# A change to a kernel

A Trainium2 kernel in raw Bass. Each change is traced through the code before it is run; then its result is given, and at the end why.

## The inputs

From the reference program:

~~~python
D_MODEL = 1024
BATCH = 1
SEQ = 1024
DEPTH = 2
DEC_BATCH = 8
DEC_SEQ = 4
PAST_LEN = 8192
PAGE_SIZE = 128
N_MIXERS = 2
BRANCH = D_MODEL
HEAD_DIM = 128
N_HEADS = BRANCH // HEAD_DIM
HEAD_DK = HEAD_DIM
HEAD_DV = HEAD_DIM
CONV_W = 3
HGRN_CHUNK = 64
N_CONV_LAYERS = (DEPTH + 1) // 2
N_HGRN_LAYERS = DEPTH // 2
RMS_EPS = 1e-6
LOG_F_FLOOR = -20.0
kernel_name = "hybrid_shortconv_hgrn2_decode_step"
_drawn_inputs = setup_inputs
def setup_inputs(seed: int = 0) -> dict:
    key = jax.random.key(seed)
    ks = jax.random.split(key, 11)
    E = BRANCH
    return {
        "x_prompt": jax.random.normal(ks[0], (BATCH, SEQ, D_MODEL), jnp.float32),
        "x_sample": jax.random.normal(ks[1], (DEC_BATCH, DEC_SEQ, D_MODEL), jnp.float32),
        "state_conv": jax.random.normal(ks[2], (N_CONV_LAYERS, DEC_BATCH, CONV_W - 1, E), jnp.float32),
        "state_hgrn": 0.5 * jax.random.normal(ks[3], (N_HGRN_LAYERS, DEC_BATCH, N_HEADS, HEAD_DK, HEAD_DV), jnp.float32),
        "norm_pre": 1.0 + 0.05 * jax.random.normal(ks[4], (DEPTH, D_MODEL), jnp.float32),
        "w_in": jax.random.normal(ks[5], (DEPTH, D_MODEL, 4 * E), jnp.float32) * D_MODEL ** -0.5,
        "conv_w": jax.random.normal(ks[6], (N_CONV_LAYERS, CONV_W, E), jnp.float32) * CONV_W ** -0.5,
        "hgrn_lb_logits": 0.5 * jax.random.normal(ks[7], (N_HGRN_LAYERS, E), jnp.float32),
        "hgrn_onorm": 1.0 + 0.05 * jax.random.normal(ks[8], (N_HGRN_LAYERS, HEAD_DV), jnp.float32),
        "w_out": jax.random.normal(ks[9], (DEPTH, E, D_MODEL), jnp.float32) * E ** -0.5,
        "norm_post": 1.0 + 0.05 * jax.random.normal(ks[10], (DEPTH, D_MODEL), jnp.float32),
    }
def setup_inputs(seed=0):
    import zlib
    import numpy as np
    out = dict(_drawn_inputs(seed))
    spreads = {}
    factors = {}
    for name, (base, spread) in spreads.items():
        noise = np.random.default_rng([zlib.crc32(name.encode()), seed]).standard_normal(out[name].shape)
        drawn = base * np.exp(spread * noise) if base else spread * noise
        out[name] = __import__('jax').numpy.asarray(drawn.astype(out[name].dtype))
    for name, factor in factors.items():
        out[name] = (out[name] * factor).astype(out[name].dtype)
    return out
~~~

## The kernel

This version passes the check below. Parts that the changes do not touch are left out, as marked.

~~~python
from contextlib import ExitStack
import concourse.bass as bass
from concourse import mybir
F32 = mybir.dt.float32
F32R = mybir.dt.float32r
U8 = mybir.dt.uint8
ALU = mybir.AluOpType
ACT = mybir.ActivationFunctionType
AX = mybir.AxisListType
P = 128
HP = P // 2
D = 1024
KT = D // P
NP = 1024
NB, NS = 8, 4
NSAMP = NB * NS
T = NP + NSAMP
CH = T // 3
NCH = 3
CK = NP // P
EPS = 1e-6
# ... lines 22 to 27 stand in the diff
HALF = D // 2
HT, QT = T // 2, T // 4
NQ = 4
KH = KT // 2
PRODUCTS = ("m1", "m2", "m6", "m7", "m5", "m4", "m3")
ORDER2 = (4, 0, 5, 1, 6, 2, 8, 3, 7)
PARTS = 4
class Events:
    def __init__(self, sem, names):
        self.sem, self.names = sem, list(names)
        self.index = {n: k for k, n in enumerate(self.names)}
        self.cursor = 0
    def now(self, name):
        assert self.names[self.cursor % len(self.names)] == name, (name, self.names[self.cursor % len(self.names)])
        self.cursor += 1
        return self.sem
    def many(self, *names):
        for n in names:
            self.now(n)
        return self.sem, len(names)
    def at(self, round_, name):
        return round_ * len(self.names) + self.index[name] + 1
def build(nc, x_prompt, x_sample, state_conv, state_hgrn, norm_pre, w_in, conv_w, lb_logits, onorm,
          w_out, norm_post, y_prompt, y_sample, conv_p, conv_s, hgrn_p, hgrn_s):
    ctx = ExitStack()
    with ctx:
        def sb(name, shape, dt=F32):
            return ctx.enter_context(nc.sbuf_tensor(name, shape, dt))
        def sem(name):
            return ctx.enter_context(nc.semaphore(name))
# ... lines 58 to 74 left out
        B_OP = {"m1": operand(reg_a, 0), "m2": operand(reg_a, 1), "m6": operand(reg_a, 2), "m7": operand(reg_a, 3),
# ... lines 76 to 83 left out
        ident = sb("ident", [P, P])
        cst = sb("cst", [P, 65])
        PRE, POST, CW, LBL, ONRM = 0, 2 * KT, 4 * KT, 7 * KT, 8 * KT
        lb = sb("lb", [P, 2, KT])
        eps = sb("eps", [P, 1])
# ... lines 89 to 92 left out
        small = sb("small", [P, 48])
# ... lines 94 to 112 left out
        UL = 2 + NP
# ... lines 114 to 116 left out
        c_gate = pl.take(T)
# ... lines 118 to 137 left out
        r_am = pl.take(CK * P)
        r_kt = pl.take((CK + 1) * P)
        r_K = pl.take(T)
        r_Q, r_f, r_q, r_kr, r_vr, r_g = [pl.take(T) for _ in range(6)]
        r_vt = pl.take((CK + 1) * P)
        r_s = pl.take(CK * P)
        assert pl.at <= ARENA
# ... lines 145 to 153 stand in the diff
        kv_stk = nc.alloc_sbuf_tensor_at("kv_stacked", [P, (CK + 1) * P], F32R, offset=arena_at + 4 * CK * P)
        r_as = sb("r_as", [NSAMP, NSAMP])
# ... lines 156 to 161 stand in the diff
        o_n = [rows_at((3 + i) * D) for i in range(2)]
        o_t = rows_at(5 * D + 224 + T)
        o_g = rows_at(8 * T + 64)
        o_tr = [rows_at(8 * T + 64 + (1 + i) * D) for i in range(2)]
        assert 8 * T + 64 + 3 * D <= ARENA
        y_smp = [rows_at(5 * D), o_tr[0]]
        STAGE_AT = (5 * D + 224 + T + D, 8 * T + 64 + 2 * D)
        stage = [nc.alloc_sbuf_tensor_at(f"sample_stage{i}", [P, 2 * KT * NSAMP], F32R, offset=arena_at + 4 * at)
                 for i, at in enumerate(STAGE_AT)]
        def o_part(i, half):
            rows = (wraw[:, 0].rearrange("p k c -> p (k c)"), wraw[:, 1].rearrange("p k c -> p (k c)"), r_q, r_vr)[i]
            return rows[:, half * HALF:(half + 1) * HALF]
        bank = [ctx.enter_context(nc.psum_tensor(f"bank{i}", [P, 512], F32)) for i in range(8)]
        x1_dram = nc.dram_tensor("x1_scratch", (T, D), F32, kind="Internal").ap()
# ... lines 176 to 181 left out
        pool_ev = Events(sem("pool_ev"), ["id0", "id"] + [f"m{m}{s}" for m in MASKED for s in "abc"]
                         + [f"b{g}{s}" for g in range(3) for s in "abc"]
                         + ["d0", "d1", "d2", "e0", "e1", "e2", "qb0", "as0"])
        S_AN = Events(sem("start_act_norm"), ["sq", "sd"])
        S_AT = Events(sem("start_act_split"), ["hi"])
        S_DN = Events(sem("start_dve_norm"), ["rs", "xn"])
        S_DT = Events(sem("start_dve_split"), ["ta", "tb"])
        S_LO = Events(sem("start_dve_lo"), ["lo"])
        T_DVE = Events(sem("sums_dve"), ["t1", "t3", "t2", "l7", "l6", "l5", "t4", "l4"])
        T_ACT = Events(sem("sums_act"), ["h5", "h7", "h6", "h4"])
        S_PE = Events(sem("start_pe"), ["ta", "tb"])
        eps_set = sem("eps_set")
        K_PE, K_DVE, K_ACT = sem("const_pe"), sem("const_dve"), sem("const_act")
        F_ACT = Events(sem("first_act"), [f"g{q}" for q in range(NQ)])
        F_DVE = Events(sem("first_dve"), ["st", "cw", "a0", "a1", "a2", "last", "o"])
        W_HI = Events(sem("block_hi"), PRODUCTS)
        W_LO = Events(sem("block_lo"), ["s3", "s1", "m1", "m2", "s2", "s4", "m6", "m7", "m5", "m4", "m3"])
        M_PE = Events(sem("block_product"), [f"{m}{q}" for m in PRODUCTS for q in range(2)])
        C_ACT = Events(sem("conv_act"), [f"{s}{side}{q}" for side in "ab" for s in ("m1", "u2", "m7") for q in range(2)]
                       + ["g1", "g0"])
        PAIR = [f"c{x}{{}}{q}" for x in ("11", "22", "21") for q in range(2)]
        C_DVE = Events(sem("conv_dve"), [n.format("a") for n in PAIR] + ["u0", "u10", "u11", "st", "cw", "a0", "a1", "a2", "last"]
                       + [n.format("b") for n in PAIR[0:2]] + ["acc0"] + [n.format("b") for n in PAIR[2:]])
        O_DVE = Events(sem("conv_out_dve"), ["acc10", "acc11", "oz", "o"])
# ... lines 206 to 208 left out
        A_PO = Events(sem("out_act"), ["s0", "s1", "sd1", "sq", "sd2"])
        V_PO = Events(sem("out_dve"), ["t0", "ms", "t1", "rs", "x1", "rs2", "xn"])
        P_TR = Events(sem("turn_pe"), ["ta", "tb"])
        V_TR = Events(sem("turn_dve"), ["ga", "gb", "lo"])
        A_TR = Events(sem("turn_act"), ["hi"])
        A_P2 = Events(sem("out2_act"), ["s0", "s1", "sd1"])
        V_P2 = Events(sem("out2_dve"), ["t0", "ms", "t1", "rs", "x"])
        first_half_x = sem("first_half_x")
        S_ACT = Events(sem("sample_low_act"), ["l0", "l1"])
        S_STG = Events(sem("sample_stage_act"), ["hi", "lo"])
# ... lines 219 to 231 stand in the diff
        s0_in, s0_out, sp_out = sem("s0_in"), sem("s0_out"), sem("sp_out")
        g_in = sem("norm_post_in")
        xr_in = [sem(f"residual_in{i}") for i in range(3)]
        stored = [sem(f"rows_stored{i}") for i in range(3)]
# ... lines 236 to 253 left out
        def rows_of(i):
            return P if i < CK else NSAMP
# ... lines 256 to 258 left out
        def _(sp):
# ... lines 260 to 270 left out
            sp.dma_start(st_vec[ONRM:ONRM + 1, :], onorm).then_inc(vec_in, 16)
            sp.dma_start(st_row[0:2 * NB, :], state_conv[0].rearrange("b w c -> (b w) c")).then_inc(cst_in, 16)
# ... lines 273 to 419 left out
        def _(pe):
# ... lines 421 to 610 left out
            for i in range(3, TT):
                pe.wait_ge(V_PO.sem, V_PO.at(i - 3, "t1"))
                for k in range(KT):
# ... lines 614 to 617 left out
                    elif i == TT - 1 and k < 2:
                        mm.then_inc(w_used, 1)
                    if (i, k) in TURN:
                        turn_rows(TURN[i, k])
            h1, o1 = planes(reg_a), planes(reg_b)
            def tokens(c, n=P):
                return slice(c * P, c * P + n)
            def level(h, m):
# ... lines 626 to 633 stand in the diff
                        at, rows = i * HP, slice(i % 2 * HP, (i % 2 + 1) * HP)
                        rhs = r_Q[:, at:at + HP].rearrange("p (b two r) -> p b two r", two=2, r=m)[:, :, 1, :]
                        mm = nc.tensor.matmul(b[rows, i * HP // 2:(i + 1) * HP // 2].rearrange("p (b r) -> p b r", r=m),
                                              r_K[:, at:at + HP], rhs, start=True, stop=True)
                mm.then_inc(PR.now(f"L{m}"), 1)
            def turn_output(h):
# ... lines 640 to 647 stand in the diff
                        turn_output(last)
                elif s == 1:
                    for c in range(NCH):
                        pe.wait_ge(bank_free[c], emptied(bank_use(NW2) + 2 + 4 * h))
                    if last is not None:
                        pe.wait_ge(o_rdy, last + 1)
                    pe.wait_ge(VR.sem, VR.at(h, "v3"))
                    for c in range(CK):
                        nc.tensor.transpose(bank[5 + c // 4][:, tokens(c % 4)], r_vr[:, tokens(c)], ident[:, :])
                    nc.tensor.transpose(bank[7][0:STK, 128:256], r_vt[:, CK * P:CK * P + STK], ident[:, :]).then_inc(PR.now("vt"), 1)
                elif s == 3:
                    pe.wait_ge(VR.sem, VR.at(h, "vs"))
                    for i in range(2 * CK):
                        at, rows = i * HP, slice(i % 2 * HP, (i % 2 + 1) * HP)
                        nc.tensor.matmul(bank[3 + i // CK][rows, i % CK * HP:(i % CK + 1) * HP], r_K[:, at:at + HP],
                                         r_Q[:, at:at + HP], start=True, stop=True)
                    nc.tensor.matmul(bank[7][0:NSAMP, 0:NSAMP], r_K[:, NP:], r_Q[:, NP:], start=True,
                                     stop=True).then_inc(PR.now("dg"), 1)
                elif s == 5:
                    pe.wait_ge(VR.sem, VR.at(h, "k3c"))
                    nc.tensor.transpose(bank[7][0:STK, 0:P], k_stk[:, 0:STK], ident[:, :]).then_inc(PR.now("kst"), 1)
                    level(h, 8)
                elif s == 6:
                    pe.wait_ge(VR.sem, VR.at(h, "w8"))
                    level(h, 16)
# ... lines 673 to 689 stand in the diff
                elif s == 7:
                    pe.wait_ge(VR.sem, VR.at(h, "w32"))
                    level(h, 64)
                elif s == 8:
                    pe.wait_ge(VR.sem, VR.at(h, "w64"))
                    for c in range(CK):
                        mm = nc.tensor.transpose(bank[5 + c // 4][:, tokens(c % 4)], r_K[:, tokens(c)], ident[:, :])
                    mm.then_inc(PR.now("kt"), 1)
                elif s == 9:
                    pe.wait_ge(AR.sem, AR.at(h, "kt"))
                    for c in range(CK):
                        mm = nc.tensor.matmul(bank[5 + c // 4][:, tokens(c % 4)], r_kt[:, tokens(c)], r_vt[:, tokens(c)],
                                              start=True, stop=True)
                    mm.then_inc(PR.now("u"), 1)
                elif s == 10:
                    pe.wait_ge(VR.sem, VR.at(h, f"s{CK - 1}"))
                    for c in range(CK):
                        dst = bank[3 + c // 4][:, tokens(c % 4)]
                        mm = nc.tensor.matmul(dst, r_am[:, tokens(c)], r_vt[:, tokens(c)], start=True, stop=(c == 0))
                        if c:
                            mm = nc.tensor.matmul(dst, r_Q[:, tokens(c)], r_s[:, tokens(c - 1)], start=False, stop=True)
                        if c % 4 == 3:
                            mm.then_inc(PR.now(f"o{c // 4}"), 1)
# ... lines 713 to 757 left out
            for s in range(12):
                if s < 2:
                    runs[s]()
                if s == 4:
                    pe.wait_ge(AR.sem, AR.at(KT - 1, "vt"))
# ... lines 763 to 800 left out
        def _(act):
            A = nc.scalar.activation
# ... lines 803 to 806 left out
            def normalise(i):
# ... lines 808 to 811 left out
                A(reg_b[0:r, 0:D], st_x[i % 3][0:r, :], ACT.Square,
                  accum_out=small[0:r, i:i + 1]).then_inc(S_AN.now("sq"), 1)
                act.wait_ge(S_AN.sem, S_AN.at(i, "sq"))
                A(small[0:r, 16 + i:17 + i], small[0:r, i:i + 1], ACT.Sqrt, bias=eps[0:r, :],
                  scale=1.0 / D).then_inc(S_AN.now("sd"), 1)
# ... lines 817 to 821 left out
            def token_hi(q):
                act.wait_ge(S_DT.sem, S_DT.at((2, 4, 6, 8)[q], "tb"))
                for kk in range(2):
                    ins = A(B_OP[(("m1", "m4"), ("m2", "m3"))[kk][q // 2]][0][:, :, q % 2 * QT:(q % 2 + 1) * QT],
                            h_raw[:, kk * KH:(kk + 1) * KH, q * QT:(q + 1) * QT], ACT.Copy)
                ins.then_inc(S_AT.now("hi"), 1)
            us = c_u[:, UL:].rearrange("p (b s) -> p b s", b=NB)
            def first_v(q):
# ... lines 830 to 832 left out
                ins = A(c_u[:, 2 + a:2 + e], bank[b][:, 0:e - a], ACT.Copy)
                if q == NQ - 1:
                    ins = A(us[:, :, 2:], bank[b][:, e - a:QT].rearrange("p (b s) -> p b s", b=NB), ACT.Copy)
# ... lines 836 to 980 left out
            def root(n, src, dst, r, scale=1.0 / D):
                return A(small[0:r, col(n, dst):col(n, dst) + 1], small[0:r, col(n, src):col(n, src) + 1], ACT.Sqrt,
                         bias=eps[0:r, :], scale=scale)
            def stage_sample(layer):
                for i, src in enumerate(planes((reg_a, reg_b)[layer])):
                    A(stage[layer][:, :].rearrange("p (k s t) -> p k s t", k=KT, s=2)[:, :, i], src[:, :, NP:],
                      ACT.Copy).then_inc(S_STG.now(("hi", "lo")[i]), 1)
            def sample_low(layer, b):
                for half in range(2):
                    A(y_smp[layer][0:NSAMP, half * HALF:(half + 1) * HALF], bank[b + half][NSAMP:2 * NSAMP, :],
                      ACT.Copy).then_inc(S_ACT.now(f"l{half}"), 1)
# ... lines 992 to 1003 left out
            def turned_hi(i):
                r = rows_of(i)
                act.wait_ge(V_TR.sem, V_TR.at(i, "gb"))
                A(planes(reg_a)[0][:, :, i * P:i * P + r], o_tr[i % 2].rearrange("p (k t) -> p k t", k=KT)[:, :, 0:r],
                  ACT.Copy).then_inc(A_TR.now("hi"), 1)
            def evac(kind, c, done, h):
# ... lines 1010 to 1016 left out
                elif kind == "z":
                    A(r_g[:, cols], src, ACT.Sigmoid).then_inc(z_sig, 1)
                elif kind == "v":
                    A(r_vr[:, cols], src, ACT.Copy).then_inc(bank_free[c], 1)
                else:
                    A(r_f[:, cols], src, ACT.Sigmoid)
                    A(r_kr[:, cols], src, ACT.Sigmoid, scale=-1.0).then_inc(bank_free[c], 1)
# ... lines 1024 to 1027 left out
            for i in range(TT):
                r = rows_of(i)
                act.wait_ge(V_PO.sem, V_PO.at(i, "ms"))
                root(i, "ms", "sd", r).then_inc(A_PO.now("sd1"), 1)
# ... lines 1032 to 1049 left out
            def turn_hi(h):
                act.wait_ge(o_rdy, h + 1)
                A(reg_b[:, bass.ds(h * 2 * T, T)], r_o, ACT.Copy).then_inc(o_hi, 1)
            states = r_s.rearrange("p (b v) -> p b v", b=NB)
            def rec(h, s, last):
                if s == 0:
                    if last is not None:
                        act.wait_ge(ot_done, last + 1)
                    act.wait_ge(VR.sem, VR.at(h, "tt"))
                    gates = r_f.rearrange("p (b n) -> p b n", n=B8)
                    two = r_tt[:, :].rearrange("p (b n) -> p b n", n=B4)
                    for dst, n, src in ((r_gk, 2, gates[:, :, 3]), (r_gk, 1, two[:, :, 1]),
                                        (r_gq, 4, gates[:, :, 4]), (r_gq, 5, two[:, :, 2])):
                        ins = A(dst.rearrange("p (b n) -> p b n", n=B8)[:, :, n], src, ACT.Copy)
                    ins.then_inc(AR.now("gc"), 1)
                elif s == 1:
# ... lines 1066 to 1070 left out
                    act.wait_ge(PR.sem, PR.at(h, "vt"))
                    A(v_stk[0:STK, :], bank[7][0:STK, P:2 * P], ACT.Copy).then_inc(AR.now("vh"), 1)
                    for half in range(2):
                        ins = A(r_vt[:, half * 512:(half + 1) * 512], bank[5 + half][:, :], ACT.Copy)
                    ins.then_inc(AR.now("vt"), 1)
                    if last is not None:
                        turn_hi(last)
                elif s == 5:
                    act.wait_ge(PR.sem, PR.at(h, "kst"))
                    act.wait_ge(pool_rec, h + 1)
# ... lines 1081 to 1090 stand in the diff
                elif s == 8:
                    act.wait_ge(PR.sem, PR.at(h, "kt"))
                    for half in range(2):
                        ins = A(r_kt[:, half * 512:(half + 1) * 512], bank[5 + half][:, :], ACT.Copy)
                    ins.then_inc(AR.now("kt"), 1)
                elif s == 10:
                    act.wait_ge(PR.sem, PR.at(h, "o1"))
# ... lines 1098 to 1106 stand in the diff
            for n, (i, c) in enumerate(FIRST):
                if n == 6:
                    for k in range(3):
                        act.wait_ge(stored[k], 48)
                    act.wait_ge(V_TR.sem, V_TR.at(TT - 1, "lo"))
# ... lines 1112 to 1127 left out
            def move_parts(first, last):
                for n in range(first, last):
                    act.wait_ge(part_done, n + 1)
                    A(o_part(n // 2, n % 2), bank[n % 3][:, :], ACT.Copy).then_inc(part_moved, 1)
# ... lines 1132 to 1136 left out
            A(r_f, r_f, ACT.Identity, bias=lbh[:, 0:1], scale=lbh[:, 1:2]).then_inc(E_ACT.now("fa"), 1)
            A(r_K, r_kr, ACT.Identity, scale=lbh[:, 1:2]).then_inc(E_ACT.now("k"), 1)
            A(r_Q, r_q, ACT.Copy).then_inc(E_ACT.now("qc"), 1)
            split_hi(0, NW3 // 2 + 1, G_OUT2 - 3)
            for s in range(12):
                rec(KT - 1, s, KT - 2)
                if s == 1:
                    for c in range(NCH):
                        act.wait_ge(proj_done, G_OUT2 - 3 + c + 1)
                        A(r_g[:, c * CH:(c + 1) * CH], bank[c][:, 0:CH], ACT.Silu).then_inc(bank_free[c], 1)
# ... lines 1147 to 1176 left out
            for n in range(TT):
# ... lines 1178 to 1182 left out
                root(n, "ms", "sd", r).then_inc(A_P2.now("sd1"), 1)
        @block.vector
        def _(dve):
# ... lines 1186 to 1190 left out
            V.memset(eps[:, :], EPS).then_inc(eps_set, 1)
            dve.wait_ge(K_PE, 1)
            V.tensor_copy(cst[:, :], bank[7][:, 0:65]).then_inc(K_DVE, 1)
# ... lines 1194 to 1196 left out
            V.tensor_tensor(st_lb[:, 0], cst[:, LBL:LBL + KT], cst[:, LBL:LBL + KT], ALU.subtract).then_inc(K_DVE, 1)
            def normalise(i):
                r = P if i < 8 else NSAMP
                dve.wait_ge(S_AN.sem, S_AN.at(i, "sd"))
                V.reciprocal(small[0:r, 32 + i:33 + i], small[0:r, 16 + i:17 + i]).then_inc(S_DN.now("rs"), 1)
                dve.wait_ge(S_DN.sem, S_DN.at(i, "rs"))
# ... lines 1203 to 1206 left out
            def token_lo(q):
                dve.wait_ge(S_AT.sem, S_AT.at(q, "hi"))
                cols = slice(q % 2 * QT, (q % 2 + 1) * QT)
                for kk in range(2):
                    op = B_OP[(("m1", "m4"), ("m2", "m3"))[kk][q // 2]]
                    ins = V.tensor_tensor(op[1][:, :, cols], h_raw[:, kk * KH:(kk + 1) * KH, q * QT:(q + 1) * QT],
                                          op[0][:, :, cols].bitcast(F32), ALU.subtract)
                ins.then_inc(S_LO.now("lo"), 1)
            us = c_u[:, UL:].rearrange("p (b s) -> p b s", b=NB)
            accs = c_acc[:, NP:].rearrange("p (b s) -> p b s", b=NB)
            def first_u(q):
# ... lines 1218 to 1221 left out
                ins = V.tensor_tensor(c_u[:, 2 + a:2 + e], c_u[:, 2 + a:2 + e], bank[b][:, 0:e - a], ALU.mult)
                if q == NQ - 1:
                    ins = V.tensor_tensor(us[:, :, 2:], us[:, :, 2:], bank[b][:, e - a:QT].rearrange("p (b s) -> p b s", b=NB),
# ... lines 1225 to 1262 left out
            def taps(j, ev, round_):
                V.tensor_copy(us[:, :, 0:2], c_st[:, bass.ds(j * 2 * NB, 2 * NB)]
                              .rearrange("p (b w) -> p b w", b=NB)).then_inc(ev.now("st"), 1)
                for w in range(3):
                    ins = V.tensor_copy(c_w[:, w:w + 1], cst[:, bass.ds(j + CW + w * KT, 1)])
# ... lines 1268 to 1285 left out
            def block_sums(p, *names):
                for name in names:
                    if name == "s3":
                        dve.wait_ge(w_in_s[0], 16 * p + 48)
                        dve.wait_ge(w_in_s[1], 16 * p + 48)
                        ins = V.tensor_tensor(S3, A11, A21, ALU.subtract)
                    elif name == "s1":
                        dve.wait_ge(W_LO.sem, W_LO.at(p, "s3"))
                        ins = V.tensor_tensor(A21, A21, A22, ALU.add)
                    elif name == "s2":
                        dve.wait_ge(W_LO.sem, W_LO.at(p, "m2"))
                        ins = V.tensor_tensor(A11, A21, A11, ALU.subtract)
                    else:
                        dve.wait_ge(W_LO.sem, W_LO.at(p, "s2"))
                        ins = V.tensor_tensor(A12, A12, A11, ALU.subtract)
# ... lines 1301 to 1372 left out
            def conv_pair(j, side, first=False, last=False):
# ... lines 1374 to 1384 left out
                else:
                    for q in range(2):
# ... lines 1387 to 1389 left out
                        ins = V.tensor_tensor(c_u[:, 2 + a:2 + e], bk[:, 0:e - a], c_gate[:, a:e], ALU.mult)
                        if q:
                            ins = V.tensor_tensor(us[:, :, 2:], bk[:, e - a:QT].rearrange("p (b s) -> p b s", b=NB),
# ... lines 1393 to 1440 left out
            def sample_sum(layer, b):
                for half in range(2):
                    own = y_smp[layer][0:NSAMP, half * HALF:(half + 1) * HALF]
                    dve.wait_ge(S_ACT.sem, S_ACT.at(layer, f"l{half}"))
                    V.tensor_tensor(own, own, bank[b + half][0:NSAMP, :], ALU.add).then_inc(S_SUM.now(f"y{half}"), 1)
                return [y_smp[layer][:, half * HALF:(half + 1) * HALF] for half in range(2)]
            def scaled_y(n, r, V_ev, A_ev, sources, x_ready, split=False):
# ... lines 1448 to 1455 left out
                V.reciprocal(col(n, "rs", r), col(n, "sd", r)).then_inc(V_ev.now("rs"), 1)
                dve.wait_ge(V_ev.sem, V_ev.at(n, "rs"))
                dve.wait_ge(xr_in[n % 3], x_ready)
                if split:
                    V.scalar_tensor_tensor(o_x[n % 3][0:r, 0:HALF], o_t[0:r, 0:HALF], col(n, "rs", r), o_x[n % 3][0:r, 0:HALF],
                                           ALU.mult, ALU.add).then_inc(first_half_x, 1)
                part = slice(HALF if split else 0, D)
                return V.scalar_tensor_tensor(o_x[n % 3][0:r, part], o_t[0:r, part], col(n, "rs", r), o_x[n % 3][0:r, part],
                                              ALU.mult, ALU.add)
            def turned(i):
                r = rows_of(i)
                dst = o_tr[i % 2].rearrange("p (k t) -> p k t", k=KT)
# ... lines 1468 to 1470 left out
                for half, (name, g_name) in enumerate((("ta", "ga"), ("tb", "gb"))):
                    dve.wait_ge(P_TR.sem, P_TR.at(i, name))
                    src = bank[6 + half][:, :].rearrange("p (k t) -> p k t", k=4)[:, :, 0:r]
                    first = PRE + KT + 4 * half
                    g = cst[:, first:first + 4].unsqueeze(2).broadcast_to([P, 4, r])
                    V.tensor_tensor(dst[:, 4 * half:4 * half + 4, 0:r], src, g, ALU.mult).then_inc(V_TR.now(g_name), 1)
# ... lines 1477 to 1485 left out
            for i in range(TT):
# ... lines 1487 to 1499 left out
                V.reciprocal(col(i, "rs2", r), col(i, "sd2", r)).then_inc(V_PO.now("rs2"), 1)
# ... lines 1501 to 1509 left out
            def pairs(ap, m):
                v = ap.rearrange("p (b two r) -> p b two r", two=2, r=m)
                return v[:, :, 0, :], v[:, :, 1, :]
            def level(h, m):
                dve.wait_ge(VR.sem, VR.at(h, f"u{m // 2}"))
                dve.wait_ge(PR.sem, PR.at(h, f"L{m}"))
                nb = NP // (2 * m)
                kl, _ = pairs(r_K[:, 0:NP], m)
                _, qr = pairs(r_Q[:, 0:NP], m)
                tt = r_tt[:, 0:NP // 2].rearrange("p (b two r) -> p b two r", two=2, r=m // 2)[:, :, :, 0]
                tl, tr = tt[:, :, 0], tt[:, :, 1]
# ... lines 1521 to 1527 stand in the diff
                        ins = V.tensor_copy(dst, b[0:m, :].rearrange("p (c t) -> p c t", c=CK)[:, :, i * m:(i + 1) * m])
                else:
                    dst = r_am.rearrange("p (c b two r) -> p c b two r", c=CK, two=2, r=m)[:, :, :, 1, :]
                    shape = [P, CK, 64 // m, m]
                    mask = masks[m][:, :].rearrange("p (b r) -> p b r", r=m)
                    ins = V.copy_predicated(dst, mask.unsqueeze(1).broadcast_to(shape),
                                            b[:, :].rearrange("p (c b r) -> p c b r", c=CK, r=m))
                ins.then_inc(VR.now(f"c{m}"), 1)
# ... lines 1536 to 1539 left out
            def prepare(h, final=False):
# ... lines 1541 to 1543 left out
                V.tensor_copy(r_vt[:, CK * P:CK * P + STK].rearrange("p (g t) -> p g t", g=3),
                              r_vr[:, NP:].unsqueeze(1).broadcast_to([P, 3, NSAMP])).then_inc(VR.now("v3"), 1)
                if final:
                    dve.wait_ge(E_ACT.sem, E_ACT.at(0, "fa"))
                else:
                    V.tensor_copy(r_Q, r_q).then_inc(VR.now("qc"), 1)
                    dve.wait_ge(VR.sem, VR.at(h, "lb"))
                    V.tensor_scalar(r_K, r_kr, lbh[:, 1:2], None, ALU.mult).then_inc(VR.now("k"), 1)
                    V.tensor_scalar(r_f, r_f, lbh[:, 1:2], lbh[:, 0:1], ALU.mult, ALU.add).then_inc(VR.now("fa"), 1)
                    dve.wait_ge(VR.sem, VR.at(h, "fa"))
                V.tensor_scalar(r_f, r_f, F_FLOOR, None, ALU.max).then_inc(*VR.many(*(("qc", "k", "fa", "f") if final else ("f",))))
                dve.wait_ge(VR.sem, VR.at(h, "f"))
                V.tensor_tensor(r_tt[:, :], every(r_f, 2, 0), every(r_f, 2, 1), ALU.mult).then_inc(VR.now("tt"), 1)
            def gate(h):
                dve.wait_ge(ot_done, h + 1)
                for a, b, src in ((0, 512, bank[5][:, :]), (512, NP, bank[6][:, :]), (NP, T, bank[7][:, 256:256 + NSAMP])):
                    ins = V.scalar_tensor_tensor(r_o[:, a:b], src, cst[:, ONRM:ONRM + 1], r_g[:, a:b], ALU.mult, ALU.mult)
                ins.then_inc(o_rdy, 1)
            def turn_lo(h):
                dve.wait_ge(o_hi, h + 1)
                V.tensor_tensor(reg_b[:, bass.ds(h * 2 * T + T, T)], r_o, reg_b[:, bass.ds(h * 2 * T, T)].bitcast(F32),
                                ALU.subtract).then_inc(o_lo, 1)
            def rec(h, s, last, final=False):
                f1, f2, f5, f6, f7 = [every(r_f, B8, i) for i in (1, 2, 5, 6, 7)]
                t1, t2, t3 = [every(r_tt[:, :], B4, i) for i in (1, 2, 3)]
                gk, gq = [[every(g, B8, i) for i in range(B8)] for g in (r_gk, r_gq)]
                if s == 0:
# ... lines 1571 to 1579 left out
                    V.reciprocal(gk[7], gq[7])
                    V.reciprocal(gq[0], gk[0]).then_inc(VR.now("ri"), 1)
# ... lines 1582 to 1589 left out
                elif s == 1:
                    dve.wait_ge(VR.sem, VR.at(h, "i1"))
                    dve.wait_ge(AR.sem, AR.at(h, "gc"))
                    dve.wait_ge(pool_one, h + 1)
                    V.tensor_tensor(r_kq, r_kq, arena[:, 0:2 * T], ALU.mult).then_inc(VR.now("kq"), 1)
                    dve.wait_ge(PR.sem, PR.at(h, "vt"))
                    dve.wait_ge(AR.sem, AR.at(h, "vh"))
                    third = slice(2 * NSAMP, 3 * NSAMP)
                    V.tensor_tensor(v_stk[third, :], bank[7][third, P:2 * P], v_stk[third, :].bitcast(F32),
                                    ALU.subtract).then_inc(VR.now("vl"), 1)
                    V.tensor_copy(r_vt[0:NSAMP, CK * P:], bank[7][0:NSAMP, P:2 * P]).then_inc(VR.now("vs"), 1)
                    if last is not None and not final:
                        turn_lo(last)
                elif s == 3:
                    dve.wait_ge(PR.sem, PR.at(h, "dg"))
# ... lines 1605 to 1607 left out
                    for half in range(2):
                        ins = V.copy_predicated(r_am[:, half * 512:(half + 1) * 512].rearrange("p (c t) -> p c t", c=4),
                                                mask8[:, :].unsqueeze(1).broadcast_to([P, 4, P]),
                                                bank[3 + half][:, :].rearrange("p (c t) -> p c t", c=4))
                    ins.then_inc(VR.now("am"), 1)
                    V.copy_predicated(r_as[:, :], mask4[:, :], bank[7][0:NSAMP, 0:NSAMP]).then_inc(VR.now("as"), 1)
                    dve.wait_ge(VR.sem, VR.at(h, "u2"))
                    quads = every(r_tt[:, :], 2, 0)
                    for i, ap in enumerate((r_Q, r_K)):
                        whole = ap[:, 0:NP].rearrange("p (b n) -> p b n", n=B8)
                        V.tensor_tensor(whole, whole, every(quads[:, 0:NP // B4], 2, i).unsqueeze(2)
                                        .broadcast_to([P, NP // B8, B8]), ALU.mult)
                        own = ap[:, NP:].rearrange("p (b two n) -> p b two n", two=2, n=B4)[:, :, i]
                        ins = V.tensor_tensor(own, own, every(quads[:, NP // B4:], 2, i).unsqueeze(2)
                                              .broadcast_to([P, NB // 2, B4]), ALU.mult)
                    ins.then_inc(VR.now("w4"), 1)
# ... lines 1624 to 1630 stand in the diff
                                  r_K[:, NP:].unsqueeze(1).broadcast_to([P, 3, NSAMP])).then_inc(VR.now("k3c"), 1)
                elif 5 <= s <= 6:
                    if s == 5:
                        dve.wait_ge(AR.sem, AR.at(h, "kts"))
                        second = slice(NSAMP, 2 * NSAMP)
# ... lines 1636 to 1638 left out
                elif s == 7:
                    level(h, 32)
                    dve.wait_ge(PR.sem, PR.at(h, "us"))
                    dve.wait_ge(VR.sem, VR.at(h, "u2"))
                    st = r_s.rearrange("p (b v) -> p b v", b=NB)
                    tot = r_tt[:, NP // 2:].rearrange("p (b two) -> p b two", two=2)[:, :, 0]
                    V.tensor_tensor(st, st, tot.unsqueeze(2).broadcast_to([P, NB, P]), ALU.mult).then_inc(VR.now("ss"), 1)
                    dve.wait_ge(VR.sem, VR.at(h, "ss"))
                    for half, name in enumerate(("sn0", "snew")):
                        V.tensor_tensor(r_s[:, half * 512:(half + 1) * 512], r_s[:, half * 512:(half + 1) * 512],
                                        bank[5 + half][:, :], ALU.add).then_inc(VR.now(name), 1)
                    level(h, 64)
                elif s == 9:
                    dve.wait_ge(PR.sem, PR.at(h, "u"))
                    dve.wait_ge(s0_out, h * 16 + 16)
                    for c in range(CK):
                        cols = slice(c * P, (c + 1) * P)
                        src = bank[5 + c // 4][:, (c % 4) * P:(c % 4 + 1) * P]
                        if c == 0:
                            ins = V.tensor_copy(r_s[:, cols], src)
                        else:
                            dve.wait_ge(VR.sem, VR.at(h, f"s{c - 1}"))
                            ins = V.scalar_tensor_tensor(r_s[:, cols], r_s[:, (c - 1) * P:c * P], r_tt[:, c * 64:c * 64 + 1],
                                                         src, ALU.mult, ALU.add)
                        ins.then_inc(VR.now(f"s{c}"), 1)
                elif s == 10:
                    for half in range(2):
                        dve.wait_ge(AR.sem, AR.at(h, f"sq{half}"))
# ... lines 1667 to 1682 stand in the diff
                cols = slice(c * CH, (c + 1) * CH)
                dve.wait_ge(sig, 3 * j + (c + 1))
                V.scalar_tensor_tensor(buf[:, cols], buf[:, cols], QSCALE if kind == "q" else 1.0, bank[c][:, 0:CH],
                                       ALU.mult, ALU.mult).then_inc(bank_free[c], 1)
            evac("q", 0, 0)
# ... lines 1688 to 1693 left out
            def iteration(j, last):
                prepare(j - 1)
                for t, kind in enumerate("qzvf"):
                    for c in range(NCH):
                        if kind == "q":
                            evac("q", c, j)
                        elif kind == "z":
# ... lines 1701 to 1753 left out
~~~

## The check

Each version is built for the chip and then run in the instruction-level simulator with its race detector on. The run must end, and the outputs must be finite and agree with the reference within bounds. A version can fail by a data race, a semaphore race, a deadlock, NaN or inf, wrong values, a read of memory that it has not written, or a refusal by the build. The simulator fills memory that was never written with NaN and refuses most reads of bytes that still belong to an earlier tile. The race detector takes semaphore waits and drains, with what follows from them, as order. Queue order serves between TensorE's matmuls and transposes, except in the row-tile case below; on another engine it does not order a compute instruction's write after an earlier compute instruction's read, whatever the distance. It also counts as data races, when nothing orders them, two engines on one PSUM bank and 32-partition quadrant, reads included; two matmuls from different row tiles of one tiling mode into one bank and quadrant; and two Pool instructions in which different Q7 cores both read or both write the same 16 partitions, the cores being counted from each operand's start partition. A wait on an engine's compute instruction covers its earlier compute instructions. Most reads of SBUF or PSUM bytes last written under another tensor's name are refused, padding included.

## Change 1, to the kernel above

~~~diff
--- before.py
+++ after.py
@@ -22,6 +22,8 @@
 F_FLOOR = 2.061153622438558e-09
 QSCALE = float(P) ** -0.5
 B4, B8 = 4, 8
+NG = 4
+GR = NSAMP // NG
 LEVELS = (8, 16, 32, 64)
 MASKED = (8, 16)
 TT = CK + 1
@@ -145,9 +147,9 @@
         r_gk, r_gq = arena[:, 0:T], arena[:, T:2 * T]
         r_kq = arena[:, (2 * CK + 1) * P:(2 * CK + 1) * P + 2 * T]
         r_tt = sb("r_tt", [P, T // 2])
-        r_qb = sb("r_qb", [P, NB * (NSAMP + NS)])
         os_at = nc.sbuf_base
         r_os = sb("r_os", [P, P])
+        r_qb = sb("r_qb", [P, (2 * NB + 1) * NS])
         STK = 3 * NSAMP
         k_stk = r_os
         v_stk = nc.alloc_sbuf_tensor_at("v_stacked", [P, P], F32R, offset=os_at)
@@ -156,6 +158,8 @@
         lbh = sb("lbh", [P, 2])
         r_o = r_kr
         r_sq = r_Q
+        def group_rows(g):
+            return slice(g * NSAMP, g * NSAMP + GR)
         def rows_at(at):
             return arena[:, at:at + D]
         o_x = [rows_at(i * D) for i in range(3)]
@@ -219,13 +223,13 @@
         S_SUM = Events(sem("sample_sum_dve"), ["y0", "y1"])
         V_Y = Events(sem("out2_sum"), ["y0", "y1"])
         q_sig, z_sig = sem("q_sig"), sem("z_sig")
-        PR = Events(sem("rec_pe"), ["vt", "dg", "kst", "L8", "L16", "os", "us", "L32", "L64",
+        PR = Events(sem("rec_pe"), ["vt", "dg", "kst", "L8", "L16", "us", "os", "L32", "L64",
                                     "kt", "u", "o0", "o1"])
         VR = Events(sem("rec_dve"), ["lb", "v3", "qc", "k", "fa", "f", "tt", "g4", "g3", "ri", "i3", "i2", "i1", "kq",
                                      "vl", "vs", "u2", "am", "as", "w4", "u4", "qb", "k3c", "kl", "w8", "c8", "u8", "w16", "c16", "u16", "w32", "c32", "u32", "ss",
                                      "sn0", "snew", "w64", "c64", "u64"]
-                    + [f"s{c}" for c in range(CK)] + ["r0", "r1", "rs", "rss", "on0", "on1", "ons"])
-        AR = Events(sem("rec_act"), ["gc", "vh", "vt", "kts", "os", "sqs", "kt", "sq0", "sq1", "sd", "sds"])
+                    + [f"s{c}" for c in range(CK)] + ["r0", "r1", "rs", "on0", "on1", "ons"])
+        AR = Events(sem("rec_act"), ["gc", "vh", "vt", "kts", "os", "sqs", "kt", "sq0", "sq1", "sd"])
         pool_rec, pool_one, am_zero = sem("rec_pool"), sem("gate_ones"), sem("am_zero")
         E_ACT = Events(sem("last_head_act"), ["fa", "k", "qc"])
         ot_done, o_rdy, o_hi, o_lo = sem("ot_done"), sem("o_rdy"), sem("o_hi"), sem("o_lo")
@@ -626,8 +630,8 @@
                 b = bank[3 + LEVELS.index(m) % 2]
                 if m >= 32:
                     for i in range(NP // (2 * m)):
-                        at = 2 * i * m
-                        mm = nc.tensor.matmul(b[0:m, i * m:(i + 1) * m], r_K[:, at:at + m], r_Q[:, at + m:at + 2 * m],
+                        at, first = 2 * i * m, (i % 2 * m if m == HP else 0)
+                        mm = nc.tensor.matmul(b[first:first + m, i * m:(i + 1) * m], r_K[:, at:at + m], r_Q[:, at + m:at + 2 * m],
                                               start=True, stop=True)
                 else:
                     for i in range(2 * CK):
@@ -640,8 +644,10 @@
                 pe.wait_ge(VR.sem, VR.at(h, "ons"))
                 for c in range(CK):
                     nc.tensor.transpose(bank[5 + c // 4][:, tokens(c % 4)], r_kt[:, tokens(c)], ident[:, :])
-                nc.tensor.transpose(bank[7][:, 256:256 + NSAMP], r_kt[0:NSAMP, CK * P:],
-                                    ident[0:NSAMP, 0:NSAMP]).then_inc(ot_done, 1)
+                for g in range(NG):
+                    rows = group_rows(g)
+                    mm = nc.tensor.transpose(bank[7][:, 256 + g * GR:256 + (g + 1) * GR], r_kt[rows, CK * P:], ident[rows, rows])
+                mm.then_inc(ot_done, 1)
             def rec(h, s, last):
                 if s == 0:
                     if last is not None:
@@ -673,17 +679,21 @@
                     pe.wait_ge(AR.sem, AR.at(h, "kts"))
                     pe.wait_ge(VR.sem, VR.at(h, "kl"))
                     pe.wait_ge(s0_in, h * 16 + 16)
-                    for b in range(NB):
-                        nc.tensor.matmul(bank[7][0:NSAMP, 0:P], r_qb[:, b * NSAMP:(b + 1) * NSAMP], r_s[:, tokens(b)],
-                                         start=(b == 0), stop=False)
-                    mm = nc.tensor.matmul(bank[7][0:NSAMP, 0:P], r_as[0:NSAMP, :], r_vt[0:NSAMP, CK * P:],
-                                          start=False, stop=True)
-                    mm.then_inc(PR.now("os"), 1)
                     pe.wait_ge(AR.sem, AR.at(h, "vt"))
                     for half in range(2):
                         mm = nc.tensor.matmul(bank[5 + half][:, :], kv_stk[0:STK, CK * P:],
                                               kv_stk[0:STK, half * 512:(half + 1) * 512], start=True, stop=True)
                     mm.then_inc(PR.now("us"), 1)
+                    for g in range(NG):
+                        nc.tensor.matmul(bank[7][group_rows(g), 0:P], r_as[0:NSAMP, g * GR:(g + 1) * GR],
+                                         r_vt[0:NSAMP, CK * P:], start=True, stop=False)
+                    for odd in range(2):
+                        for g in range(NG):
+                            b = 2 * g + odd
+                            at = b * GR + (0 if odd else NS)
+                            mm = nc.tensor.matmul(bank[7][group_rows(g), 0:P], r_qb[:, at:at + GR], r_s[:, tokens(b)],
+                                                  start=False, stop=bool(odd))
+                    mm.then_inc(PR.now("os"), 1)
                 elif s == MID:
                     pe.wait_ge(VR.sem, VR.at(h, "w16"))
                     level(h, 32)
@@ -1081,10 +1091,10 @@
                     A(kv_stk[0:STK, CK * P:], bank[7][0:STK, 0:P], ACT.Copy).then_inc(AR.now("kts"), 1)
                 elif s == 6:
                     act.wait_ge(PR.sem, PR.at(h, "os"))
-                    A(r_os[0:NSAMP, :], bank[7][0:NSAMP, 0:P], ACT.Copy).then_inc(AR.now("os"), 1)
+                    A(r_os[:, :], bank[7][:, 0:P], ACT.Copy).then_inc(AR.now("os"), 1)
                     act.wait_ge(AR.sem, AR.at(h, "os"))
-                    A(bank[7][0:NSAMP, P:2 * P], r_os[0:NSAMP, :], ACT.Square,
-                      accum_out=small[0:NSAMP, CK:CK + 1]).then_inc(AR.now("sqs"), 1)
+                    A(bank[7][:, P:2 * P], r_os[:, :], ACT.Square,
+                      accum_out=small[:, CK:CK + 1]).then_inc(AR.now("sqs"), 1)
                 elif s == 7:
                     act.wait_ge(VR.sem, VR.at(h, "snew"))
                     act.dma_start(hgrn_s[0, :, bass.ds(h, 1)].rearrange("b h k v -> k (b h) v"), states).then_inc(s0_out, 16)
@@ -1098,9 +1108,7 @@
                     for half in range(2):
                         A(r_sq[:, half * 512:(half + 1) * 512], bank[3 + half][:, :], ACT.Square).then_inc(AR.now(f"sq{half}"), 1)
                     act.wait_ge(VR.sem, VR.at(h, "r1"))
-                    A(small[:, 16:16 + CK], small[:, 0:CK], ACT.Sqrt, bias=eps[:, :], scale=1.0 / P).then_inc(AR.now("sd"), 1)
-                    A(small[0:NSAMP, 16 + CK:17 + CK], small[0:NSAMP, CK:CK + 1], ACT.Sqrt, bias=eps[0:NSAMP, :],
-                      scale=1.0 / P).then_inc(AR.now("sds"), 1)
+                    A(small[:, 16:17 + CK], small[:, 0:CK + 1], ACT.Sqrt, bias=eps[:, :], scale=1.0 / P).then_inc(AR.now("sd"), 1)
                     act.wait_ge(VR.sem, VR.at(h, f"s{CK - 1}"))
                     act.dma_start(hgrn_p[0, 0, bass.ds(h, 1)].rearrange("h k v -> k (h v)"),
                                   r_s[:, (CK - 1) * P:]).then_inc(sp_out, 16)
@@ -1521,7 +1529,12 @@
                 V.tensor_tensor(qr, qr, tl.unsqueeze(2).broadcast_to([P, nb, m]), ALU.mult)
                 V.tensor_tensor(kl, kl, tr.unsqueeze(2).broadcast_to([P, nb, m]), ALU.mult).then_inc(VR.now(f"w{m}"), 1)
                 b = bank[3 + LEVELS.index(m) % 2]
-                if m >= 32:
+                if m == HP:
+                    dst = r_am[0:m, :].rearrange("p (c two t) -> p c two t", two=2, t=P)[:, :, :, m:]
+                    for odd in range(2):
+                        src = b[odd * m:(odd + 1) * m, :].rearrange("p (c two t) -> p c two t", two=2, t=m)
+                        ins = V.tensor_copy(dst[:, :, odd], src[:, :, odd])
+                elif m >= 32:
                     for i in range(64 // m):
                         rows, cols = slice(2 * i * m, (2 * i + 1) * m), slice((2 * i + 1) * m, (2 * i + 2) * m)
                         dst = r_am[rows, :].rearrange("p (c t) -> p c t", c=CK)[:, :, cols]
@@ -1624,7 +1637,7 @@
                     dve.wait_ge(VR.sem, VR.at(h, "w4"))
                     tl, tr = [every(r_tt[:, 0:NP // 2], B4, 2 * i) for i in range(2)]
                     V.tensor_tensor(tl, tl, tr, ALU.mult).then_inc(VR.now("u4"), 1)
-                    V.tensor_copy(r_qb[:, :].rearrange("p (b s) -> p b s", b=NB)[:, :, 0:NS],
+                    V.tensor_copy(r_qb[:, NS:].rearrange("p (b two s) -> p b two s", two=2, s=NS)[:, :, 0],
                                   r_Q[:, NP:].rearrange("p (b s) -> p b s", b=NB)).then_inc(VR.now("qb"), 1)
                     dve.wait_ge(pool_rec, h + 1)
                     V.tensor_copy(k_stk[:, 0:STK].rearrange("p (g t) -> p g t", g=3),
@@ -1667,16 +1680,14 @@
                         V.tensor_reduce(small[:, 4 * half:4 * half + 4], r_sq[:, half * 512:(half + 1) * 512]
                                         .rearrange("p (c v) -> p c v", c=4), AX.X, ALU.add).then_inc(VR.now(f"r{half}"), 1)
                     dve.wait_ge(AR.sem, AR.at(h, "sd"))
-                    V.reciprocal(small[:, 32:32 + CK], small[:, 16:16 + CK]).then_inc(VR.now("rs"), 1)
-                    dve.wait_ge(AR.sem, AR.at(h, "sds"))
-                    V.reciprocal(small[0:NSAMP, 32 + CK:33 + CK], small[0:NSAMP, 16 + CK:17 + CK]).then_inc(VR.now("rss"), 1)
-                    dve.wait_ge(VR.sem, VR.at(h, "rss"))
+                    V.reciprocal(small[:, 32:33 + CK], small[:, 16:17 + CK]).then_inc(VR.now("rs"), 1)
+                    dve.wait_ge(VR.sem, VR.at(h, "rs"))
                     for half in range(2):
                         V.tensor_tensor(r_kt[:, half * 512:(half + 1) * 512].rearrange("p (c v) -> p c v", c=4),
                                         bank[3 + half][:, :].rearrange("p (c v) -> p c v", c=4),
                                         small[:, 32 + 4 * half:36 + 4 * half].unsqueeze(2).broadcast_to([P, 4, P]),
                                         ALU.mult).then_inc(VR.now(f"on{half}"), 1)
-                    V.tensor_scalar(r_kt[0:NSAMP, CK * P:], r_os[0:NSAMP, :], small[0:NSAMP, 32 + CK:33 + CK], None,
+                    V.tensor_scalar(r_kt[:, CK * P:], r_os[:, :], small[:, 32 + CK:33 + CK], None,
                                     ALU.mult).then_inc(VR.now("ons"), 1)
             def evac(kind, c, j):
                 sig, buf = (q_sig, r_q) if kind == "q" else (z_sig, r_g)
~~~

### Trace

1. The hunks in order.
- NG = 4 and GR = 8 are new.
- r_qb shrinks from 8·36 = 288 to 68 columns and is allocated after r_os, and os_at is taken just before r_os.
- group_rows(g) gives partitions 32g to 32g+8.
- PR swaps "us" and "os". VR loses "rss" and AR loses "sds".
- PE level m = 64 puts odd blocks at bank 4 rows 64..127.
- turn_output splits the sample transpose into four, into bank 7 columns 256..287.
- PE s==6 does "us" first, then r_as and r_qb products into four quadrants of bank 7.
- ACT copies and squares all 128 rows, and one Sqrt covers nine columns.
- DVE c64 is two copies. The qb copy has a new layout. One reciprocal covers nine columns, and ons writes all rows of r_kt[:, CK*P:].

2. Allocation. `os_at = nc.sbuf_base` is followed at once by `r_os = sb("r_os", [P, P])`, so v_stk at os_at still lies on r_os. r_qb comes after it and is smaller. No overlap arises.

3. r_qb layout. The copy writes columns 4+8b to 8+8b.
- b=0 (even): at = 4, columns 4..11, data then zeros.
- b=1 (odd): at = 8, columns 8..15, where 8..11 are the gap and 12..15 the data.
- b=6: at = 52, columns 52..59, data at 52..55.
- b=7: at = 56, columns 56..63, data at 60..63.

Within group g, rows 0..3 are batch 2g and rows 4..7 are batch 2g+1, which matches queries 8g..8g+7 from `r_as[0:NSAMP, g * GR:(g + 1) * GR]`. The gaps must be zero. The "qb0" Pool event suggests the fill, but its line is left out.

4. Accumulation in bank 7. Each quadrant's first product is the r_as one with start=True, and the zero region is the bank times the written quadrant, so group 1's start does not disturb group 0. Two start=False products then add on the same eight rows. Within a quadrant the r_as product has 32 contraction rows and the r_qb ones have 128; both start at row 0 and differ in tiling mode, so this is not two row tiles of one mode. Columns start at 0, 32, 64 and 96, all legal output starts.

5. Does the us/os swap break a wait? DVE s==7 overwrites r_s for "ss" after `dve.wait_ge(PR.sem, PR.at(h, "us"))`, and "us" no longer covers the r_s reads of "os". However, `level(h, 32)` runs earlier in the same DVE branch and waits for PR "L32", which comes after "os" in the new list and on the queue. The r_s write is therefore ordered. ACT waits for "os" itself. The emission order L16, us, os, L32 agrees with the Events list.

6. Inputs of "os": r_as ("as"), r_qb ("qb") and r_vt ("vs") all precede VR "kl", which PE waits on. r_s has the s0_in wait. Banks 5 and 6 have AR "vt". "kl" also ends the read of bank 7 rows 32..63 before "os" overwrites some of them.

7. ACT reads all of bank[7][:, 0:P]. Rows 8..31 of the first three quadrants hold the "kst" transposes, or rows of it. Rows 96..127 were last filled by earlier use of bank 7: `turned` reads all 128 rows of `bank[6 + half]` for i<8, so the turn transposes wrote them. The unused rows are finite junk, squared with eps added, and only group rows are consumed later. This is neither NaN nor unwritten.

8. r_os over all rows. The k_stk readers are finished through PE "kst", and v_stk's Pool readers through pool_rec. The os write is under the name r_os and ons reads it under that name. ons also overwrites kv_stk bytes in rows 32..127 of the last block; their PE reader "us" was waited on in DVE s==7. The next kts follows PR "kst" of the next head, which is behind turn_output on the PE queue.

9. small. Column 8 is now written on 128 partitions by sqs. The Sqrt waits for VR "r1", DVE reached r1 after AR sq0 and sq1, and those follow sqs, so the same-engine read is ordered. `rs` waits for "sd", and DVE's own wait moves to "rs". No printed line still names rss or sds.

10. Level 64. There are eight blocks: i=0 to rows 0..63, columns 0..63; i=1 to rows 64..127, columns 64..127; i=7 to rows 64..127, columns 448..511. The DVE source for odd=1 takes rows 64..127, blocks 1, 3, 5, 7; the target is r_am rows 0..63, columns 64..127 of chunks 1, 3, 5, 7. Shapes are [64, 4, 64] on both sides. The contraction is 128 rows, so only column tiles differ. This is correct.

11. turn_output: `nc.tensor.transpose(bank[7][:, 256 + g * GR:256 + (g + 1) * GR], r_kt[rows, CK * P:], ident[rows, rows])`.
- g=0: operands on partitions 0..7, output partitions 0..127, columns 256..263.
- g=1: partitions 32..39, same outputs, columns 264..271.
- g=2: 64..71, columns 272..279.
- g=3: 96..103, columns 280..287.

The values are right: ident's diagonal blocks are identities and ons wrote those rows. But which array rows are used? The Trainium skill's TensorE page says the row tile follows the operands' start partition. Eight rows starting at 32 or 96 need the 32-row tile, so the four are row tiles 0, 32, 64 and 96 of one mode, each with 128 output columns. All four write bank 7 in all four quadrants.

12. Does anything order them? The loop contains no wait, and only the last instruction carries `mm.then_inc(ot_done, 1)`. The Trainium skill's PSUM page states that different row tiles may not access one bank at the same time and that software must synchronise them; two such writes of one tiling mode into one bank and quadrant raise the collision error at 4 or more fp32 columns per matmul. Disjoint columns do not help, since the conflict is per bank and quadrant. Queue order is the ordering that fails across row tiles. The old code had one transpose here, from rows 0..31, hence no such pair. The eight preceding transposes contract 128 rows and go to banks 5 and 6, so they neither conflict nor separate the four.

13. Weighing. Reordering, layouts, sums and widened rows hold on the printed lines. The zero fill of r_qb is unseen. The four adjacent transposes from four row tiles into bank 7 have no order on any schedule, and they are reached when the first head's output is turned. The forecast is a PSUM data race there.

Verdict before the run: it fails with a data race (chance of passing: 5 in 100).

### Result

The version failed with a data race.

~~~text
PsumBankConflict: PSUM bank conflict (core 0): PE WRITE(bank7) and the earlier PE WRITE(bank7) both use PSUM bank 7, partitions 0-31, and nothing orders them: the earlier instruction is PE instruction #4006 and engine PE is only synchronized with PE instructions through #3949. PSUM collision: two Tensor Engine matmuls from different row tiles (stationary operands at SBUF partitions 0 and 32, tiling mode 32x128) write the same PSUM bank quadrant (partitions 0-127 and 0-127) without ordering. The PE array runs different row tiles of one tiling mode concurrently; on trn2 this is NRT error 1004 (PSUM_COLLISION) at 4 or more fp32 columns per matmul and silently wrong sums at 1-2 columns.
Prior Instruction I-3140 :  PE Matmult out=[dt.float32@bank7_set+256:[[512, 128], [1, 8]]] in=[dt.float32@ident_set:[[128, 8], [1, 8]], dt.float32@arena_set+2048:[[11800, 8], [1, 128]]] start_tensor_calc=True stop_tensor_calc=True is_transpose=True tile_size=(32, 128) tile_position=(0, 0) 
Current Instruction I-3141 :  PE Matmult out=[dt.float32@bank7_set+264:[[512, 128], [1, 8]]] in=[dt.float32@ident_set+4128:[[128, 8], [1, 8]], dt.float32@arena_set+379648:[[11800, 8], [1, 128]]] start_tensor_calc=True stop_tensor_calc=True is_transpose=True tile_size=(32, 128) tile_position=(32, 0) 
~~~

## Trying a fix

Steps 11 and 12 found this fault: instructions I-3140 and I-3141 are the g=0 and g=1 transposes in `turn_output`, at tile positions (0, 0) and (32, 0), bank 7 columns 256 and 264. One 128-row product with selected `ident` columns removes the pair.

~~~diff
--- before.py
+++ after.py
@@ -645,8 +645,7 @@
                 for c in range(CK):
                     nc.tensor.transpose(bank[5 + c // 4][:, tokens(c % 4)], r_kt[:, tokens(c)], ident[:, :])
-                for g in range(NG):
-                    rows = group_rows(g)
-                    mm = nc.tensor.transpose(bank[7][:, 256 + g * GR:256 + (g + 1) * GR], r_kt[rows, CK * P:], ident[rows, rows])
-                mm.then_inc(ot_done, 1)
+                nc.tensor.matmul(bank[7][:, 256:256 + NSAMP].rearrange("p (g t) -> p g t", g=NG), r_kt[:, CK * P:],
+                                 ident[:, :].rearrange("p (g t) -> p g t", g=NG)[:, :, 0:GR],
+                                 start=True, stop=True).then_inc(ot_done, 1)
             def rec(h, s, last):
                 if s == 0:
~~~

A single instruction contracts all 128 rows, so no second row tile remains. `ident` columns 32g to 32g+7 pick the group rows and fill columns 256 to 287 in sample order, so `gate` and the one `ot_done` increment stay unchanged. Unused rows now enter multiplied by zero: `ons` writes them, but a NaN there would spread. Their finiteness and the zero gaps of `r_qb` rest on left-out lines; both are likely sound. Chance of passing: 85 in 100.

The patched version passed the check.

The pass confirms that one 128-row product into bank 7 closes the race, and that no NaN from the unused rows reached the outputs; the patched version was not run on a chip. This is a cure: no second row tile is left in the loop's place. It gives up the four separate small transposes and now rests on finite values in every row of `r_kt[:, CK * P:]`, which the forecast calls likely from left-out lines.

## Why change 1 failed

The deciding rule is in both the message and the Trainium skill's PSUM page: TensorE writes from different row tiles of one tiling mode into one bank and quadrant must be ordered by software.

The fault is one that a chip meets too: at 8 fp32 columns per transpose, the page and the message give PSUM_COLLISION.

The trace in hindsight. The forecast before the first run was right. Steps 11 and 12 decided it, and they hold when recounted.

Step 3 left the zero fill of `r_qb` to an unseen Pool line. Step 6 relied on the left-out lines around "kl", and step 8 on unseen Pool readers behind `pool_rec`. Step 7 is false for rows 96..103: the "os" products of group 3 write them before ACT copies them, so only rows 104..127 keep what earlier use of bank 7 left. Its finding of finite junk matters more in the patched version, where the unused rows are multiplied by zero and summed.

The patched version keeps the new `r_qb` layout, the us/os swap, the full-row copy and the level 64 placement, and it passes, so the simulator finds no fault in them. That does not settle them for a chip.

To carry over. When transposes or matmuls have operands that start at different 32-partition groups, work out each one's row tile, and check that no two from different row tiles of one tiling mode write the same PSUM bank and quadrant without an order between them, even at disjoint columns.
